# A change to a kernel

A Trainium2 kernel in Tile. Each change is traced through the code before it is run; then its result is given, and at the end why.

## The inputs

From the reference program:

~~~python
D_MODEL = 1024
BATCH = 1
SEQ = 1024
DEPTH = 2
BLOCK = 128
A_HEADS = 8
A_HEAD_DIM = 64
A_WIDTH = A_HEADS * A_HEAD_DIM
DILATED = ((128, 1), (512, 4), (2048, 16))
B_WIDTH = D_MODEL - A_WIDTH
SCONV_WIDTH = 3
IN_SPLITS = (A_WIDTH, A_WIDTH, A_WIDTH, B_WIDTH, B_WIDTH, B_WIDTH)
IN_WIDTH = sum(IN_SPLITS)
RET_HEADS = 4
RET_KDIM = D_MODEL // RET_HEADS
RET_VDIM = 2 * D_MODEL // RET_HEADS
RET_CHUNK = 128
ROPE_BASE = 10000.0
D_FF = 2816
FFN_CONV_WIDTH = 3
EPS = 1e-6
N_EVEN = (DEPTH + 1) // 2
N_ODD = DEPTH // 2
kernel_name = "hybrid_dilated_shortconv_retention_trunk"
_drawn_inputs = setup_inputs
def setup_inputs(seed: int = 0) -> dict:
    key = jax.random.key(seed)
    ks = jax.random.split(key, 24)
    nrm = lambda k, shape, s: jax.random.normal(k, shape, jnp.float32) * s
    gain = lambda k, shape: 1.0 + 0.02 * jax.random.normal(k, shape, jnp.float32)
    D = D_MODEL
    return {
        "x": jax.random.normal(ks[0], (BATCH, SEQ, D), jnp.float32),
        "even_norm": gain(ks[1], (N_EVEN, D)),
        "even_w_in": nrm(ks[2], (N_EVEN, D, IN_WIDTH), D ** -0.5),
        "even_q_gain": gain(ks[3], (N_EVEN, A_HEAD_DIM)),
        "even_k_gain": gain(ks[4], (N_EVEN, A_HEAD_DIM)),
        "even_sconv_w": nrm(ks[5], (N_EVEN, SCONV_WIDTH, B_WIDTH), SCONV_WIDTH ** -0.5),
        "even_w_out": nrm(ks[6], (N_EVEN, A_WIDTH + B_WIDTH, D), (A_WIDTH + B_WIDTH) ** -0.5),
        "odd_norm": gain(ks[7], (N_ODD, D)),
        "ret_wq": nrm(ks[8], (N_ODD, D, RET_HEADS * RET_KDIM), D ** -0.5),
        "ret_wk": nrm(ks[9], (N_ODD, D, RET_HEADS * RET_KDIM), D ** -0.5),
        "ret_wv": nrm(ks[10], (N_ODD, D, RET_HEADS * RET_VDIM), D ** -0.5),
        "ret_wg": nrm(ks[11], (N_ODD, D, RET_HEADS * RET_VDIM), D ** -0.5),
        "ret_gn_gain": gain(ks[12], (N_ODD, RET_HEADS, RET_VDIM)),
        "ret_wo": nrm(ks[13], (N_ODD, RET_HEADS * RET_VDIM, D), (RET_HEADS * RET_VDIM) ** -0.5),
        "ffn_norm": gain(ks[14], (DEPTH, D)),
        "ffn_w_up": nrm(ks[15], (DEPTH, D, 2 * D_FF), D ** -0.5),
        "ffn_conv_w": nrm(ks[16], (DEPTH, FFN_CONV_WIDTH, 2 * D_FF), FFN_CONV_WIDTH ** -0.5),
        "ffn_w_down": nrm(ks[17], (DEPTH, D_FF, D), D_FF ** -0.5),
    }
def setup_inputs(seed=0):
    import zlib
    import numpy as np
    out = dict(_drawn_inputs(seed))
    spreads = {}
    factors = {'even_q_gain': 8.0,
     'even_k_gain': 8.0,
     'odd_norm': 3.258,
     'ret_gn_gain': 6.847,
     'ffn_norm': 2.822}
    for name, (base, spread) in spreads.items():
        noise = np.random.default_rng([zlib.crc32(name.encode()), seed]).standard_normal(out[name].shape)
        drawn = base * np.exp(spread * noise) if base else spread * noise
        out[name] = __import__('jax').numpy.asarray(drawn.astype(out[name].dtype))
    for name, factor in factors.items():
        out[name] = (out[name] * factor).astype(out[name].dtype)
    return out
~~~

## The kernel

This version passes the check below. Parts that the changes do not touch are left out, as marked.

~~~python
from itertools import chain
import numpy as np
import concourse.bass as bass
import concourse.tile as tile
from concourse import mybir
F32 = mybir.dt.float32
F32R = mybir.dt.float32r
AF = mybir.ActivationFunctionType
ALU = mybir.AluOpType
P = 128
T = 1024
D = 1024
NT = T // P
KT = D // P
HALF = 512
DFF = 2816
NFF = DFF // P
AH = 8
EPS = 1e-6
RAW = 5
HL = 7
KH = NFF // 2
AHEAD = 2
LOADS = 4
FILL = (1, 2)
PLAN = "s0 q0 s1 q1 r0 t0 s2 q2 c0 r1 t1 s3 q3 c1 r2 t2 c2 r3 h4 t3 c3 h4"
PLAN_LATE = "t0 c0 s2 q2 t1 s3 q3 c1 r2 t2 c2 r3 t3 h4 c3 h4"
PLAN_DOWN = (
    "a0 d2 a1 d2 a2 d2 a3 d5 A0 A1 b0 b1 B0 B1",
    "d3 t0 c0 d3 t1 c1 d3 h1 d2 b2 A2 B2 b3 h1 t2 c2 h2 A3 B3 t3 c3 h4",
)
SFILL = ((1, 1, 2), (1, 0, 2))
OFILL = ((0, 1, 1, 0), (1, 1, 1, 0))
PAIRS = (((0, 2), (1, 3), (4, 6), (5, 7)), ((0, 4), (1, 5), (2, 6), (3, 7)))
ORDER = tuple(t for p in PAIRS[0] for t in p)
PASSES = ((0, 0), (0, 1), (1, 0))
def _constants():
    ident = np.eye(P, dtype=np.float32)
    delta = np.arange(P)[:, None] - (np.arange(T)[None, :] - (T - P))
# ... lines 40 to 42 left out
    mask = np.where(count > 0, np.log(np.maximum(count, 1)), -1e30).astype(np.float32)
    tri = np.ones((P, HALF), np.float32)
    tri[:, :P] = np.triu(np.ones((P, P), np.float32))
    half = 128
    inv = np.float32(10000.0) ** (-np.arange(half, dtype=np.float32) / np.float32(half))
# ... lines 48 to 51 left out
    for h in range(4):
        lg = np.log1p(-(2.0 ** (-5.0 - h)))
        dq, dk = np.exp(lg * (t - HALF)), np.exp(lg * (HALF - t)) / 16.0
        for i, tab in enumerate((cos * dq, sin * dq, cos * dk, sin * dk)):
            for s in range(2):
                rot[h, s, :, i, :] = tab[:, s * HALF : (s + 1) * HALF]
    return {"c_ident": ident, "c_mask": mask, "c_tri": tri, "c_rot": rot}
def trunk(tc, a):
    nc = tc.nc
    act, dve, pool, pe, sync = nc.scalar, nc.vector, nc.gpsimd, nc.tensor, nc.sync
    PSUM = bass.MemoryType.PSUM
    uid = [0]
    def nm(s):
        uid[0] += 1
        return f"{s}_{uid[0]}"
    class Pool:
        def __init__(self, name, side="left", space=None):
            kw = {} if space is None else {"space": space}
            if space is None:
                kw["reuse_waits"] = "tile"
            self.cm = tc.tile_pool(name=nm(name), bufs=1, side=side, **kw)
            self.p = self.cm.__enter__()
        def tile(self, shape, tag, bufs=1, dt=F32):
            return self.p.tile(shape, dt, tag=tag, name=nm(tag), bufs=bufs)
        def close(self):
            self.cm.__exit__(None, None, None)
    def psum_pool(name):
        return Pool(name, space=PSUM)
    def f(ap):
        return ap.bitcast(F32)
    def split(hi, lo, src, eng=None):
        act.copy(hi, src)
        (eng or pool).tensor_tensor(lo, src, f(hi), ALU.subtract)
    cp = Pool("cp")
    wp = Pool("wp")
    xp = Pool("xp")
    sm = Pool("sm")
    ident = cp.tile([P, P], "ident")
    mhalf = cp.tile([P, 8], "mhalf")
    cols = cp.tile([P, 30], "cols")
    qgain = cp.tile([P, 1], "qgain")
    xb = xp.tile([P, NT, D], "xb")
    def load(src, n=512):
        raw = wp.tile([P, 512], "raw", RAW)
        sync.dma_start(out=raw if n == 512 else raw.rearrange("p (a n) -> p a n", n=n), in_=src)
        return raw
    def hilo(src, into=None, eng=None):
        hl = wp.tile([P, 2, 512], "hl", HL, F32R) if into is None else into
        split(hl[:, 0, :], hl[:, 1, :], src, eng)
        return hl
    def col_block(w, c0, half):
        return load(w[half * 512 : (half + 1) * 512, c0 : c0 + P].rearrange("(a p) n -> p a n", p=P), P)
    def row_block(w, r, c0):
        return load(w[r * P : (r + 1) * P, c0 : c0 + 512])
    def w_cols(w, c0):
        b = [hilo(col_block(w, c0, i)) for i in range(2)]
        return lambda s, k: b[k // 4][:, s, (k % 4) * P : (k % 4 + 1) * P]
    def w_rows(w, r):
        return [hilo(row_block(w, r, hf * 512)) for hf in range(2)]
    def rsqrt_mean(out, ss, n, width):
        pool.tensor_scalar(out, ss, 1.0 / n, EPS, ALU.mult, ALU.add)
        pool.tensor_tensor(out, out, mhalf[:, :width], ALU.pow)
    def row_gains(g, parts):
        for i, t in enumerate(parts):
            sync.dma_start(out=t, in_=g[0:1, i * HALF : (i + 1) * HALF].to_broadcast([P, HALF]))
        return parts
    def inverse_rms(xt, junk):
        ss = sm.tile([P, 1], "ss", 4)
        act.activation(junk, xt, AF.Square, accum_out=ss)
        r = sm.tile([P, 1], "rr", 8)
        rsqrt_mean(r, ss, D, 1)
        return r
    def normed(xt, r, g, xn):
        for i in range(2):
            cs = slice(i * HALF, (i + 1) * HALF)
            dve.scalar_tensor_tensor(xn[:, cs], xt[:, cs], r, g[i], ALU.mult, ALU.mult)
        return xn
    def turn(xn, h, bank):
        pt = bank()
        for k in range(4):
            pe.transpose(pt[:, k * P : (k + 1) * P], xn[:, (4 * h + k) * P : (4 * h + k + 1) * P], ident)
        return pt.rearrange("p (k t) -> p k t", k=4)
    def combine(n, pts, xc, t12, t34):
        ts = slice(n * P, (n + 1) * P)
        b11, b12, b21, b22 = pts
        t1, t2, t3, t4 = (
            t[:, i * HALF : (i + 1) * HALF].rearrange("p (k t) -> p k t", k=4) for t in (t12, t34) for i in range(2)
        )
        def put(b, src, eng):
            split(xc[b][:, 0, :, ts], xc[b][:, 1, :, ts], src, eng)
        act.copy(t4, b12)
# ... lines 143 to 151 left out
    def strassen(w, c1, c2, xc, fp, banks, out, spare=None, lay=0):
        np_ = len(banks)
        width = HALF // np_
        subs = {11: pool, 12: pool, 22: pool} if np_ == 1 else {}
        def product(u, hl, b, first=True):
            for k in range(4):
                for i, (ws, xs) in enumerate(PASSES):
                    pe.matmul(
                        u, hl[:, ws, k * P : (k + 1) * P], xc[b][:, xs, k, cols_],
                        start=(first and k == 0 and i == 0), stop=(k == 3 and i == 2), skip_group_check=True,
                    )
        def half(u, i):
            if lay:
                return u.rearrange("p (b a t) -> p b a t", a=2, b=2)[:, i, ps_ : ps_ + 2 // np_, :]
            return u.rearrange("p (a b t) -> p a b t", a=2, b=2)[:, ps_ : ps_ + 2 // np_, i, :]
        def v(u):
            return u.rearrange("p (a t) -> p a t", t=256)
        def s_tile():
            return fp.tile([P, 512], "s", 3)
        hl = {}
        def weights(name, src, into=None):
            if name not in hl:
                hl[name] = hilo(src, into, subs.get(name, dve))
        for n, bank in enumerate(banks):
            cols_, ps_ = slice(n * width, (n + 1) * width), n
            if n == 0:
# ... lines 178 to 188 left out
                u1, u2 = fp.tile([P, T], "u", 4), fp.tile([P, T], "u", 4)
# ... lines 190 to 226 left out
    def sweep(lhs, ws, tiles, bank, after=None):
        n = len(ws)
        for t in tiles:
            for hf in range(2):
                o = bank()
                for j in range(n):
                    for i, (ls, w) in enumerate(PASSES):
                        pe.matmul(
                            o, lhs[j](ls, t), ws[j][hf][:, w, :],
                            start=(j == 0 and i == 0), stop=(j == n - 1 and i == 2),
                        )
                xs = xb[:, t, hf * 512 : (hf + 1) * 512]
                dve.tensor_tensor(xs, xs, o, ALU.add)
            if after:
                after(t)
            yield
    def run(gen):
        for _ in gen:
            pass
    xtp = Pool("xtp")
    xT = xtp.tile([P, 2, KT, T], "xT", dt=F32R)
    vp = Pool("vp")
    vf = vp.tile([P, NT, HALF], "vf")
    np_ = Pool("nrm", "right")
    w_in = a["even_w_in"][0]
    def load_x(t):
        sync.dma_start(out=xb[:, t, :], in_=a["x"][0, t * P : (t + 1) * P, :])
    load_x(0)
    sync.dma_start(out=ident, in_=a["c_ident"])
    g0 = row_gains(a["even_norm"][0:1], [np_.tile([P, HALF], f"g{i}") for i in range(2)])
    load_x(1)
    r0 = np_.tile([P, P], "r0")
# ... lines 259 to 270 left out
    def sconv(k, j):
        return cols[:, 4 * k + j : 4 * k + j + 1]
    def gncol(h, j):
        return cols[:, 12 + 4 * h + j : 13 + 4 * h + j]
    ps = psum_pool("ps1")
    def n_bank():
        return ps.tile([P, 512], "n", 4)
    def n_rows(t):
        xn = np_.tile([P, D], "xn", 2)
        return normed(xb[:, t, :], inverse_rms(xb[:, t, :], xn), g0, xn)
# ... lines 281 to 293 left out
    dve.tensor_scalar(qgain, cols[:, 28:29], cols[:, 29:30], 0.125, ALU.mult, ALU.mult)
    def natural(w, c0, half, banks):
        for k in range(KT):
            hl = early.pop(0) if early else hilo(row_block(w, k, c0))
            for t in range(4):
                t0 = (half * 4 + t) * P
                for i, (xs, ws) in enumerate(PASSES):
                    pe.matmul(
                        banks[t], xT[:, xs, k, t0 : t0 + P], hl[:, ws, :],
                        start=(k == 0 and i == 0), stop=(k == KT - 1 and i == 2),
                    )
    flip = [0]
    def four_banks():
        flip[0] ^= 1
        return [ps.tile([P, 512], "nu"[flip[0]], 4) for _ in range(4)]
    xq = xb.rearrange("p (c two) d -> p c two d", two=2)
    for isk in (1, 0):
        for half in range(2):
            banks = four_banks()
            natural(w_in, 512 * isk, half, banks)
            for t in range(4):
                tt = half * 4 + t
                sq = np_.tile([P, 512], "sq", 2)
                act.activation(sq, banks[t], AF.Square)
                ss = np_.tile([P, AH], "ss8", 4)
                dve.tensor_reduce(ss, sq.rearrange("p (h d) -> p h d", h=AH), mybir.AxisListType.X, ALU.add)
                r = np_.tile([P, AH], "rr8", 4)
# ... lines 321 to 327 left out
    for half in range(2):
# ... lines 329 to 336 left out
    msk = tp.tile([P, T], "msk")
    sync.dma_start(out=msk, in_=a["c_mask"])
    def halves(w, c0):
        hl = w_cols(w, c0)
        for hf in range(2):
            u = ps.tile([P, 512], "u", 2)
            for k in range(KT):
                for i, (ws, xs) in enumerate(PASSES):
                    pe.matmul(
                        u, hl(ws, k), xT[:, xs, k, hf * 512 : (hf + 1) * 512],
                        start=(k == 0 and i == 0), stop=(k == KT - 1 and i == 2),
                    )
                yield None
            yield slice(hf * 512, (hf + 1) * 512), u
    def gated_conv(c):
        z = tp.tile([P, T], "z")
# ... lines 353 to 368 left out
    def softmax(qk, qb, fill):
        probs = [], []
        for i in (2 * qb, 2 * qb + 1):
            nk = (i + 1) * P
            pr_ = [tp.tile([P, T], "p", 6) for _ in range(2)]
            mx = [None, None]
            for k0 in range(0, nk, 512):
                n = min(512, nk - k0)
                sp = [ps.tile([P, 512], "s", 3) for _ in range(2)]
# ... lines 378 to 384 left out
                for h in range(2):
                    m2 = tp.tile([P, 1], "mx", 8)
                    dve.tensor_tensor_reduce(
                        pr_[h][:, k0 : k0 + n], sp[h][:, :n], msk[:, T - nk + k0 : T - nk + k0 + n], 1.0,
                        -3e38 if mx[h] is None else mx[h], ALU.add, ALU.max, m2,
                    )
                    mx[h] = m2
                fill(1)
            for h in range(2):
                ng = tp.tile([P, 1], "ng", 4)
                dve.tensor_scalar(ng, mx[h], -1.0, None, ALU.mult)
                dn = tp.tile([P, 1], "dn", 4)
                act.activation(pr_[h][:, :nk], pr_[h][:, :nk], AF.Exp, bias=ng, accum_out=dn)
                rd = tp.tile([P, 1], "rd", 4)
                dve.reciprocal(rd, dn)
                dve.tensor_scalar(pr_[h][:, :nk], pr_[h][:, :nk], rd, None, ALU.mult)
                probs[h].append(pr_[h])
        return probs
    def weigh(probs, vh, st, head, qb, fill):
        h0 = head * 64
        pv = ps.tile([P, 256], "pv")
        def product(ph, blocks):
            for kb, col, n in blocks:
                for s in range(2):
                    pe.matmul(
                        pv[:, 256 - n :], vh[:, kb, head].rearrange("p s d -> p (s d)"),
                        ph[:, s, col : col + n], start=(kb == 0 and s == 0), stop=(kb == 2 * qb + 1 and s == 1),
                    )
        held = None
        for kg in range(qb + 1):
            pt = ps.tile([P, 512], "pt", 2)
            last = kg == qb
            blocks = []
            for kb, col, qs in ((2 * kg, 0, (0, 1)), (2 * kg + 1, 256, (1,) if last else (0, 1))):
                for n, q in enumerate(qs):
                    pe.transpose(pt[:, col + n * P : col + (n + 1) * P], probs[q][:, kb * P : (kb + 1) * P], ident)
                blocks.append((kb, col, len(qs) * P))
            w = 384 if last else 512
            ph = tp.tile([P, 2, 512], "ph", 2, dt=F32R)
            act.copy(ph[:, 0, :w], pt[:, :w])
            dve.tensor_tensor(ph[:, 1, :w], pt[:, :w], f(ph[:, 0, :w]), ALU.subtract)
            if held is not None:
                product(*held)
            held = ph, blocks
# ... lines 429 to 431 left out
        tmp = tp.tile([64, 256], "pvt", 2)
        act.copy(tmp, pv[64:128, :])
        dve.tensor_tensor(st[h0 : h0 + 64, qb * 256 : (qb + 1) * 256], pv[0:64, :], tmp, ALU.add)
    def heads(pr, fill):
        qk = tp.tile([P, 2, 2, T], "qk", dt=F32R)
        for half in range(2):
            for s in (1, 0):
                pt = ps.tile([P, 512], "pt", 2)
                for t in range(4):
                    tt = half * 4 + t
                    pe.transpose(pt[:, t * P : (t + 1) * P], xb[:, 2 * pr + s, tt * P : (tt + 1) * P], ident)
                hs = slice(half * 512, (half + 1) * 512)
                if s == 0:
                    act.mul(qk[:, s, 0, hs], pt, qgain)
                    dve.scalar_tensor_tensor(qk[:, s, 1, hs], pt, qgain, f(qk[:, s, 0, hs]), ALU.mult, ALU.subtract)
                else:
                    act.copy(qk[:, s, 0, hs], pt)
                    dve.tensor_tensor(qk[:, s, 1, hs], pt, f(qk[:, s, 0, hs]), ALU.subtract)
                fill(1)
        return qk
    def values(pr):
        vh = tp.tile([P, NT, 2, 2, 64], "vh", dt=F32R)
        vs = vf[:, :, pr * P : (pr + 1) * P].rearrange("p t (h d) -> p t h d", h=2)
        act.copy(vh[:, :, :, 0, :], vs)
        dve.tensor_tensor(vh[:, :, :, 1, :], vs, f(vh[:, :, :, 0, :]), ALU.subtract)
        return vh
    w_out = a["even_w_out"][0]
    mix = {}
    def gather(js, into, src=None):
        for j in js:
            hl = into.tile([P, 2, T], "h" if j == 6 else f"ab{j}", dt=F32R)
            split(hl[:, 0, :], hl[:, 1, :], xb[:, j, :] if src is None else src, dve if j in (1, 5, 0, 6) else None)
            mix[j] = hl
            if src is None:
                load_x(j)
    def project(js, tiles, bank, after=None):
        return sweep(
            [lambda s, t, h=mix[j]: h[:, s, t * P : (t + 1) * P] for j in js],
            [w_rows(w_out, (j // 2) + (4 if j % 2 else 0)) for j in js], tiles, bank, after,
        )
    def u_bank():
        return ps.tile([P, 512], "u", 2)
    def filler():
        for c in range(4):
            while at["heads"] <= c:
                yield
            yield from gated_conv(c)
        while at["values"] < 4 or at["pairs"] < 3:
            yield
        vp.close()
        xtp.close()
        mix["mp"] = Pool("mp")
        mix["ab"] = Pool("ab")
        gather((1, 3, 5, 7, 0, 2, 4), mix["ab"])
        for js in ((1, 3), (5, 7)):
            for _ in project(js, (1, 3, 5, 7, 0, 2, 4, 6), u_bank):
                yield from (None,) * 4
    steps = filler()
    def fill(n):
        for _ in range(n):
            next(steps, None)
    units = [(pr, qb) for pr in range(4) for qb in range(4)]
    st3 = tp.tile([P, T], "st3")
    at = {"heads": 1, "values": 1, "pairs": 0}
    qk, vh = heads(0, lambda n: None), values(0)
    held = softmax(qk, 0, lambda n: None)
    for n, (pr, qb) in enumerate(units):
        probs = held
        out = st3 if pr == 3 else xb[:, 2 * pr, :]
        fill(FILL[0])
        weigh(probs[0], vh, out, 0, qb, fill)
        if n + 1 < len(units):
            pr2, qb2 = units[n + 1]
            if pr2 != pr:
# ... lines 506 to 511 left out
        weigh(probs[1], vh, out, 1, qb, fill)
        if n + 1 < len(units) and pr2 != pr:
            vh = values(pr2)
            at["values"] += 1
            at["pairs"] += 1
    run(steps)
    mp = mix["mp"]
    gather((6,), mp, st3)
    tp.close()
    ps.close()
    ps = psum_pool("ps3")
    def o_bank():
        return ps.tile([P, 512], "o", 4)
    def b_bank():
        return ps.tile([P, 512], "b", 4)
    for js in ((0, 2), (4,)):
        run(project(js, ORDER, o_bank))
    mix["ab"].close()
    wk = Pool("wk")
    xcp = {}
    def open_xc():
        for b in (2, 5, 3, 4, 6, 1, 0):
            xcp[b] = Pool("xc", "right")
    def close_xc(*parts):
        for b in parts:
            xcp[b].close()
    def xc_tiles():
        return [xcp[b].tile([P, 2, 4, HALF], "xc", dt=F32R) for b in range(7)]
    open_xc()
    def u_tile():
        return mp.tile([P, T], "u", 4)
    def h_tile():
        return mp.tile([P, 2, T], "h", dt=F32R)
    class Norming:
        def __init__(self, g, lay=0):
            self.g = row_gains(g, [wk.tile([P, HALF], "g", 2) for _ in range(2)])
            self.pairs = PAIRS[lay]
            self.r, self.rows, self.pts = {}, {}, {}
        def play(self, plan, xc=None, sweep=None, head=None):
            for what, n in plan.split():
                n = int(n)
                if what in "sdh":
                    for _ in range(2 if what == "s" else n):
                        next(head if what == "h" else sweep)
                elif what in "qab":
                    for i in {"q": (0, 1), "a": (0,), "b": (1,)}[what]:
                        t = self.pairs[n][i]
                        self.r[t] = inverse_rms(xb[:, t, :], wk.tile([P, T], "s", 3, mybir.dt.bfloat16))
                elif what in "rAB":
                    for i in {"r": (0, 1), "A": (0,), "B": (1,)}[what]:
                        t = self.pairs[n][i]
                        self.rows[t] = normed(xb[:, t, :], self.r[t], self.g, u_tile())
                elif what == "t":
                    self.pts[n] = [turn(self.rows[t], h, b_bank) for h in range(2) for t in self.pairs[n]]
                else:
                    combine(n, self.pts[n], xc, u_tile(), u_tile())
    def first_block(w, c1, c2, xc, lay=0):
        us = []
        def spare():
            return h_tile().rearrange("p s (a n) -> p (s a) n", a=2)[:, :2, :]
        return strassen(w, c1, c2, xc, Both, (o_bank, b_bank), us, spare, lay), us
    class Both:
        @staticmethod
        def tile(shape, tag, bufs):
            return (mp if tag == "u" else wk).tile(shape, tag, bufs)
    xc = xc_tiles()
    nrm = Norming(a["ffn_norm"][0:1])
    head = first_block(a["ffn_w_up"][0], 0, NFF * P, xc)
    nrm.play(PLAN, xc, project((6,), ORDER, o_bank), head[0])
    dp = Pool("dp", space=bass.MemoryType.DRAM)
    hs = dp.tile([NFF, P, T], "hs")
    ts = dp.tile([KH, P, HALF], "ts")
    def down_steps(w):
        left, right, kept = {}, {}, {}
        pools = [Pool("qa")]
        count = [0]
        def rows(j, k):
            if len(pools) == 1 and k == 3:
                close_xc(6, 4, 3, 5, 2)
                pools.append(Pool("qb"))
            t = pools[-1].tile([P, T], "h", 6 if k < 3 else 2 * KH - 6)
            sync.dma_start(out=t, in_=hs[j * KH + k])
            return t
        def raw():
            return wp.tile([P, HALF], "raw", RAW)
        def rhs(i, j, k):
            return row_block(w, i * KH + k, j * HALF)
        def hl_tile():
            count[0] += 1
            if count[0] % 5 < 3:
                return wp.tile([P, 2, 512], "hl", HL, F32R)
            return mp.tile([P, 2, 512], "u", 4, F32R)
        def both(src, eng=dve):
            return hilo(src, hl_tile(), eng)
        def s_tile():
            return wk.tile([P, HALF], "s", 3)
        def add(o, x, y, op):
            dve.tensor_tensor(o, x, y, op)
            return o
        def load_12(k):
            left[k], right[k] = rows(0, k), rows(1, k)
            return rhs(0, 0, k), rhs(1, 0, k)
        def make_12(k, b11, b21):
            a11, a21, a12, a22 = (t[k][:, i * HALF : (i + 1) * HALF] for t in (left, right) for i in range(2))
            p1 = both(a11), both(b11)
            s1 = kept[k] = pools[k >= 3].tile([P, HALF], "s1", 3 if k < 3 else KH - 3)
            add(s1, a21, a22, ALU.add)
            p2 = both(a12), both(b21)
            add(a21, a11, a21, ALU.subtract)
            return [p1, p2]
        def load_56(k):
            return rhs(0, 0, k), rhs(0, 1, k), rhs(1, 1, k)
        def make_56(k, b11, b12, b22):
            a11, s1 = left[k][:, :HALF], kept[k]
            t1 = add(s_tile(), b12, b11, ALU.subtract)
            p5 = both(s1), both(t1)
            add(s1, s1, a11, ALU.subtract)
            t2 = add(a11, b22, t1, ALU.subtract)
            return [p5, (both(s1), both(t2))]
        def load_37(k):
            return rhs(1, 1, k), rhs(0, 1, k)
        def make_37(k, b22, b12):
            a12, s3 = right[k][:, :HALF], left[k][:, HALF:]
            s4 = add(a12, a12, kept[k], ALU.subtract)
            p3 = both(s4), both(b22)
            t3 = add(s_tile(), b22, b12, ALU.subtract)
            return [p3, (both(s3), both(t3))]
        def quarter(src):
            hl = hl_tile()
            split(hl[:, 0, :256], hl[:, 1, :256], src, dve)
            return hl
        def load_4(k):
            return (rhs(1, 0, k),)
        def make_4(k, b21):
            t4 = left[k][:, :HALF]
            add(t4, b21, t4, ALU.subtract)
            p4 = quarter(right[k][:, HALF : HALF + 256]), both(t4)
            act.dma_start(out=ts[k], in_=t4)
            return [p4]
        def load_4b(k):
            t4, a22 = raw(), raw()
            sync.dma_start(out=t4, in_=ts[k])
            sync.dma_start(out=a22[:, :256], in_=hs[KH + k, :, HALF + 256 : T])
            return t4, a22
        def make_4b(k, t4, a22):
            return [(quarter(a22[:, :256]), both(t4))]
        x, y = [o_bank() for _ in range(4)], [b_bank() for _ in range(4)]
        def product(l, r, banks, cols, start, stop):
            for o, c in zip(banks, cols):
                for i, (ls, ws) in enumerate(PASSES):
                    pe.matmul(
                        o, l[:, ls, c * P : (c + 1) * P], r[:, ws, :],
                        start=(start and i == 0), stop=(stop and i == 2), skip_group_check=True,
                    )
        def evict(banks, t0, j):
            for n, o in enumerate(banks):
                c = xb[:, t0 + n, j * HALF : (j + 1) * HALF]
                dve.tensor_tensor(c, c, o, ALU.add)
        four, two = range(4), range(2)
        groups = (
            (load_12, make_12, [(x, four, True), (y, four, True)], [(y, 0, 0), (x, 0, 0)]),
            (load_56, make_56, [(y, four, True), (x, four, False)], [(y, 4, 1), (x, 0, 1)]),
            (load_37, make_37, [(y, four, False), (x, four, False)], [(y, 0, 1), (x, 4, 1)]),
            (load_4, make_4, [(x[:2], two, False)], [(x[:2], 4, 0)]),
            (load_4b, make_4b, [(x[2:], two, False)], [(x[2:], 6, 0)]),
        )
        steps = [(g, k) for g in range(len(groups)) for k in range(KH)]
        loaded, made = {}, {}
        for n in range(-LOADS, len(steps)):
            m = n + LOADS
            if m < len(steps):
                g, k = steps[m]
                loaded[m] = groups[g][0](k)
            m = n + AHEAD
            if 0 <= m < len(steps):
                g, k = steps[m]
                made[m] = groups[g][1](k, *loaded.pop(m))
            if n >= 0:
                g, k = steps[n]
                for (l, r), (banks, cols, start) in zip(made.pop(n), groups[g][2]):
                    product(l, r, banks, cols, start and k == 0, k == KH - 1)
                if k == KH - 1:
                    for e in groups[g][3]:
                        evict(*e)
                if (g, k) == (3, KH - 1):
                    for p in pools[::-1]:
                        p.close()
            yield
    def ffn(l, xc, head, lay, tail):
        w_up, w_down = a["ffn_w_up"][l], a["ffn_w_down"][l]
        cc = wk.tile([P, 132], "cc")
        cw = a["ffn_conv_w"][l].rearrange("k (j c) -> k j c", c=P)
        def conv_columns():
            rows = u_tile()
            sync.dma_start(out=rows[:88, :P], in_=cw[0:2].rearrange("k j c -> (k j) c"))
            sync.dma_start(out=rows[:44, P : 2 * P], in_=cw[2])
            pc = o_bank()
            pe.transpose(pc[:, :88], rows[:88, :P], ident[:88, :88])
            pe.transpose(pc[:, 88:132], rows[:44, P : 2 * P], ident[:44, :44])
            dve.tensor_copy(cc, pc[:, :132])
        def wcol(k, j):
            return cc[:, 44 * k + j : 44 * k + j + 1]
        def conv(j, us):
            cs = u_tile(), u_tile()
            for jj, u, c in ((NFF + j, us[1], cs[1]), (j, us[0], cs[0])):
                act.mul(c, u, wcol(2, jj))
                for d in (1, 2):
                    dve.scalar_tensor_tensor(c[:, d:], u[:, :-d], wcol(2 - d, jj), c[:, d:], ALU.mult, ALU.add)
            act.activation(cs[0], cs[0], AF.Silu)
            dve.tensor_tensor(cs[0], cs[0], cs[1], ALU.mult)
            return cs[0]
        held = []
        def store():
            for j, h in held:
                act.dma_start(out=hs[j], in_=h)
            held.clear()
        done = [0]
        def advance(n):
            for _ in range(n):
                next(d[0])
            done[0] += n
        def until(g):
            advance(LOADS + g * KH - done[0])
        d = []
        for j in range(NFF):
            us = head[1] if j == 0 else []
            steps = head[0] if j == 0 else strassen(
                w_up, j * P, (NFF + j) * P, xc, Both, ((o_bank, b_bank)[j % 2],), us, lay=lay
            )
            for n, _ in enumerate(steps):
                if n == 2:
                    store()
                if j == NFF - 1 and n >= 3:
                    if n == 3:
                        close_xc(0, 1)
                        d.append(down_steps(w_down))
                    advance(1)
            if j == 0:
                conv_columns()
            held.append((j, conv(j, us)))
        advance(2)
        store()
        tail(until, d[0])
    nxt = {}
    def to_ret(until, down):
        until(3)
        nrm = Norming(a["odd_norm"][0:1], 1)
        nrm.play(PLAN_DOWN[0], sweep=down)
        open_xc()
        nxt["xc"] = xc_tiles()
        nxt["head"] = first_block(a["ret_wq"][0], 0, P, nxt["xc"], 1)
        nrm.play(PLAN_DOWN[1], nxt["xc"], down, nxt["head"][0])
    ffn(0, xc, head, 0, to_ret)
    scr = dp.tile([48, P, T], "scr")
    xc = nxt["xc"]
    pairs = []
    for h in range(4):
        for name, n in (("ret_wq", 2), ("ret_wk", 2), ("ret_wv", 4), ("ret_wg", 4)):
            pairs += [(a[name][0], (h * n + i) * P, name == "ret_wg") for i in range(0, n, 2)]
    def fetch(t, h, i, n, half):
        ts = slice(half * HALF, (half + 1) * HALF)
        sync.dma_start(out=t, in_=scr[h * 12 + i : h * 12 + i + n, :, ts].rearrange("a p t -> p a t"))
        return t
    def table(t, h, half, s):
        sync.dma_start(out=t, in_=a["c_rot"][h, half, :, 2 * s : 2 * s + 2, :])
        return t
    def pair_tile():
        return u_tile().rearrange("p (a t) -> p a t", a=2)
    def fetch_q(h, half):
        q = f(h_tile()).rearrange("p s (a t) -> p s a t", a=2)
        return table(q[:, 0], h, half, 0), fetch(q[:, 1], h, 0, 2, half)
    def fetch_k(h, half):
        return table(rt[0].tile([P, 2, HALF], "tab"), h, half, 1), fetch(pair_tile(), h, 2, 2, half)
    rt = {}
    wo = a["ret_wo"][0]
    def rotate(s, tab, raw):
        u0, u1, cs, sn = raw[:, 0, :], raw[:, 1, :], tab[:, 0, :], tab[:, 1, :]
        dst = rt[1].tile([P, 2, 2, HALF], f"qk{s}", dt=F32R)
        r = rt[0].tile([P, 2, HALF], "kf") if s else pair_tile()
        for i in range(2):
            t = wk.tile([P, HALF], "s", 3)
            dve.tensor_tensor(t, u1, (sn, cs)[i], ALU.mult)
            dve.tensor_tensor(r[:, i, :], u0, (cs, sn)[i], ALU.mult)
            (dve if i == s else pool).tensor_tensor(r[:, i, :], r[:, i, :], t, (ALU.subtract, ALU.add)[i])
        split(dst[:, 0], dst[:, 1], r, dve if s else pool)
        return dst, r
    def values_h(vt, bank=b_bank):
        v = rt[2].tile([P, 2, 4, HALF], "v", dt=F32R)
        for t in range(4):
            pt = bank()
            for c in range(4):
                pe.transpose(pt[:, c * P : (c + 1) * P], vt[:, c, t * P : (t + 1) * P], ident)
            act.copy(v[:, 0, t, :], pt)
            dve.tensor_tensor(v[:, 1, t, :], pt, f(v[:, 0, t, :]), ALU.subtract)
        return v
    SOFF = (0, 512, 896, 1152)
    def scores(q, k):
        sT = rt[3].tile([P, 2, 1280], "sT", dt=F32R)
        for j in range(4):
# ... lines 811 to 818 left out
            t = wk.tile([P, HALF], "s", 3)
            dve.tensor_tensor(t[:, :n], b[:, :n], unit0["tri"][:, :n], ALU.mult)
            split(sT[:, 0, SOFF[j] : SOFF[j] + n], sT[:, 1, SOFF[j] : SOFF[j] + n], t[:, :n], (pool, dve)[j % 2])
        return sT
    def key_rows(kf):
        kn = rt[3].tile([P, 4, HALF], "ky", dt=F32R).rearrange("p t (s d) -> p t s d", s=2)
        for t in range(4):
            pt = b_bank()
            for d in range(2):
                pe.transpose(pt[:, d * P : (d + 1) * P], kf[:, d, t * P : (t + 1) * P], ident)
            act.copy(kn[:, t, 0, :], pt[:, :256])
            dve.tensor_tensor(kn[:, t, 1, :], pt[:, :256], f(kn[:, t, 0, :]), ALU.subtract)
        return kn
    def first_state(kn, v):
        pd = [o_bank(), o_bank()]
        for t in range(4):
            for d in range(2):
# ... lines 836 to 840 left out
        st = rt[3].tile([P, 2, 2, HALF], "st", dt=F32R)
        for d in range(2):
            act.copy(st[:, 0, d, :], pd[d])
            dve.tensor_tensor(st[:, 1, d, :], pd[d], f(st[:, 0, d, :]), ALU.subtract)
        return st
    def outputs(half, q, v, sT, st):
        y = f(rt[3].tile([P, 4, HALF], "ky", dt=F32R))
        for t in range(4):
# ... lines 849 to 852 left out
            for n, (l, r) in enumerate(terms):
                for i, (ls, rs) in enumerate(PASSES):
                    pe.matmul(
                        o, l[:, ls, :], r[:, rs, :], start=(n == 0 and i == 0), stop=(n == len(terms) - 1 and i == 2)
                    )
            bs, mv, r = rt[3].tile([P, 6], "bs", 2), rt[3].tile([P, 2], "mv", 2), sm.tile([P, 1], "rr", 8)
            dve.bn_stats(bs, o)
            dve.bn_aggr(mv, bs)
            rsqrt_mean(r, mv[:, 1:2], 1, 1)
            dve.tensor_scalar(y[:, t, :], o, mv[:, 0:1], r, ALU.subtract, ALU.mult)
            fill(OFILL[half][t])
        return y
    def gated(h, y, gt, last):
        yT = [yp.tile([P, 2, 2, HALF], "ya", dt=F32R)]
        yT.append(
            h_tile().rearrange("p s (c t) -> p s c t", c=2) if last else yp.tile([P, 2, 2, HALF], "yb", dt=F32R)
        )
        for c in range(4):
            pt = b_bank()
            for t in range(4):
                pe.transpose(pt[:, t * P : (t + 1) * P], y[:, t, c * P : (c + 1) * P], ident)
            dve.scalar_tensor_tensor(gt[:, c, :], pt, gncol(h, c), gt[:, c, :], ALU.mult, ALU.mult)
            d = yT[c // 2][:, :, c % 2]
            split(d[:, 0], d[:, 1], gt[:, c, :], (pool, dve)[c % 2])
        return yT
    def wo_sweep(half, h, yT, g, tiles, after=None):
        def lhs(j):
            return lambda s, t: yT[g][:, s, j, (t - 4 * half) * P : (t - 4 * half + 1) * P]
        return sweep(
            [lhs(j) for j in range(2)], [w_rows(wo, h * 4 + 2 * g + j) for j in range(2)], tiles, o_bank, after
        )
    def fetch_v(h, half):
        return fetch(rt[0].tile([P, 4, HALF], "vt"), h, 4, 4, half)
    def fetch_g(h, half):
        return fetch(rt[3].tile([P, 4, HALF], "gt"), h, 8, 4, half)
    unit0 = {}
    def last_block(steps):
        raw_q = fetch_q(0, 0)
        raw_k = fetch(pair_tile(), 0, 2, 2, 0)
        yield next(steps)
        close_xc(0)
        rt[0] = Pool("rt0")
        unit0["v"] = fetch_v(0, 0)
        unit0["tri"] = rt[0].tile([P, HALF], "tri")
        sync.dma_start(out=unit0["tri"], in_=a["c_tri"])
        yield next(steps)
        close_xc(1)
        rt[1] = Pool("rt1")
        unit0["q"] = rotate(0, *raw_q)
        unit0["k"] = rotate(1, table(rt[0].tile([P, 2, HALF], "tab"), 0, 0, 1), raw_k)
        yield next(steps)
        close_xc(6)
        rt[2] = Pool("rt2")
        unit0["vs"] = values_h(unit0["v"], o_bank)
        yield from steps
        close_xc(4, 3, 5, 2)
        rt[3] = Pool("rt3")
    for n, (w, c0, gate) in enumerate(pairs):
        us = [] if n else nxt["head"][1]
        steps = strassen(w, c0, c0 + P, xc, Both, ((b_bank, o_bank)[n % 2],), us, lay=1) if n else nxt["head"][0]
        run(steps if n + 1 < len(pairs) else last_block(steps))
        for i, u in enumerate(us):
            if gate:
                act.activation(u, u, AF.Silu)
            act.dma_start(out=scr[2 * n + i], in_=u)
    yp = Pool("yp")
    units = [(h, half) for h in range(4) for half in range(2)]
    (q, _), (k, kf) = unit0["q"], unit0["k"]
    v, gt = unit0["vs"], fetch_g(0, 0)
    steps = iter(())
    for n, (h, half) in enumerate(units):
        more = n + 1 < len(units)
        sT = scores(q, k)
        fill(SFILL[half][0])
# ... lines 927 to 937 left out
            v = values_h(vt)
        if more:
            run(steps)
        else:
            fill(2)
        yT = gated(h, y, gt, not more)
        if not more:
            run(steps)
            nrm = Norming(a["ffn_norm"][1:2])
            nrm.play("q0 r0 q1 r1")
        if more:
            gt = fetch_g(*units[n + 1])
            tiles = range(4 * half, 4 * half + 4)
            steps = chain(*[wo_sweep(half, h, yT, g, tiles) for g in range(2)])
    run(wo_sweep(half, h, yT, 0, ORDER[4:]))
    for p in (yp, rt[3], rt[2], rt[1], rt[0]):
        p.close()
    open_xc()
    xc = xc_tiles()
    head = first_block(a["ffn_w_up"][1], 0, NFF * P, xc)
    nrm.play(PLAN_LATE, xc, wo_sweep(half, h, yT, 1, ORDER[4:]), head[0])
    def to_out(until, down):
        def put(t, cs=slice(0, D)):
            sync.dma_start(out=a["out"][0, t * P : (t + 1) * P, cs], in_=xb[:, t, cs])
        until(3)
        next(down)
        next(down)
        for t in range(4):
            put(t)
            next(down)
        for t in (6, 7):
            put(t, slice(HALF, D))
        for _ in range(5):
            next(down)
        next(down)
        next(down)
        for t in (4, 5):
            put(t)
        run(down)
        for t in (6, 7):
            put(t, slice(0, HALF))
    ffn(1, xc, head, 0, to_out)
    for p in (ps, dp, wk, mp, sm, xp, wp, cp):
        p.close()
_INS = [
# ... lines 983 to 986 left out
def kernel(**inputs):
# ... lines 988 to 991 left out
    for name, v in [(n, inputs[n]) for n in _INS] + list(_constants().items()):
        v = np.ascontiguousarray(v)
        arrays[f"in_{name}"] = v
        aps[name] = nc.dram_tensor(f"in_{name}", v.shape, mybir.dt.from_np(v.dtype), kind="ExternalInput").ap()
    aps["out"] = nc.dram_tensor("out_0", (1, T, D), F32, kind="ExternalOutput").ap()
# ... lines 997 to 1001 left out
~~~

## The check

Each version is built for the chip and then run in the instruction-level simulator with its race detector on. The run must end, and the outputs must be finite and agree with the reference within bounds. A version can fail by a data race, a semaphore race, a deadlock, NaN or inf, wrong values, a read of memory that it has not written, or a refusal by the build. The simulator fills memory that was never written with NaN and refuses most reads of bytes that still belong to an earlier tile. Tile gives a tile its slot at its first write; tiles of one tag take their slots in the order in which the code first writes them, while other ready work may be reordered; a deadlock over slots is found when the kernel is built. The race detector takes semaphore waits and drains, with what follows from them, as order. Queue order serves between TensorE's matmuls and transposes, except in the row-tile case below; on another engine it does not order a compute instruction's write after an earlier compute instruction's read, whatever the distance. It also counts as data races, when nothing orders them, two engines on one PSUM bank and 32-partition quadrant, reads included; two matmuls from different row tiles of one tiling mode into one bank and quadrant; and two Pool instructions in which different Q7 cores both read or both write the same 16 partitions, the cores being counted from each operand's start partition. A wait on an engine's compute instruction covers its earlier compute instructions. Most reads of SBUF or PSUM bytes last written under another tensor's name are refused, padding included.

## Change 1, to the kernel above

~~~diff
--- before.py
+++ after.py
@@ -23,11 +23,11 @@
 AHEAD = 2
 LOADS = 4
 FILL = (1, 2)
-PLAN = "s0 q0 s1 q1 r0 t0 s2 q2 c0 r1 t1 s3 q3 c1 r2 t2 c2 r3 h4 t3 c3 h4"
-PLAN_LATE = "t0 c0 s2 q2 t1 s3 q3 c1 r2 t2 c2 r3 t3 h4 c3 h4"
+PLAN = "s0 q0 s1 q1 r0 t0 s2 q2 c0 r1 s3 q3 t1 c1 h1 r2 t2 h1 c2 r3 h1 t3 h1 c3 h4"
+PLAN_LATE = "d1 t0 d1 c0 r1 d1 t1 d1 c1 d2 q2 h1 r2 d1 t2 d1 q3 h1 c2 r3 h1 t3 h1 c3 h4"
 PLAN_DOWN = (
-    "a0 d2 a1 d2 a2 d2 a3 d5 A0 A1 b0 b1 B0 B1",
-    "d3 t0 c0 d3 t1 c1 d3 h1 d2 b2 A2 B2 b3 h1 t2 c2 h2 A3 B3 t3 c3 h4",
+    "a0 d2 a1 d2 a2 d2 a3 d2 A0 d3 b0 b1 B0 A1 B1",
+    "d1 t0 d1 c0 d4 t1 c1 d3 h1 d2 b2 A2 B2 b3 h1 t2 c2 h2 A3 B3 t3 c3 h4",
 )
 SFILL = ((1, 1, 2), (1, 0, 2))
 OFILL = ((0, 1, 1, 0), (1, 1, 1, 0))
@@ -459,14 +459,18 @@
     mix = {}
     def gather(js, into, src=None):
         for j in js:
-            hl = into.tile([P, 2, T], "h" if j == 6 else f"ab{j}", dt=F32R)
-            split(hl[:, 0, :], hl[:, 1, :], xb[:, j, :] if src is None else src, dve if j in (1, 5, 0, 6) else None)
+            if j == 4:
+                hl = [mix["mp"].tile([P, T], "u", 5, F32R) for _ in range(2)]
+            else:
+                t = into.tile([P, 2, T], "h" if j == 6 else f"ab{j}", dt=F32R)
+                hl = [t[:, s, :] for s in range(2)]
+            split(*hl, xb[:, j, :] if src is None else src, dve if j in (1, 5, 0, 6) else None)
             mix[j] = hl
             if src is None:
                 load_x(j)
     def project(js, tiles, bank, after=None):
         return sweep(
-            [lambda s, t, h=mix[j]: h[:, s, t * P : (t + 1) * P] for j in js],
+            [lambda s, t, h=mix[j]: h[s][:, t * P : (t + 1) * P] for j in js],
             [w_rows(w_out, (j // 2) + (4 if j % 2 else 0)) for j in js], tiles, bank, after,
         )
     def u_bank():
@@ -524,8 +528,7 @@
         return ps.tile([P, 512], "o", 4)
     def b_bank():
         return ps.tile([P, 512], "b", 4)
-    for js in ((0, 2), (4,)):
-        run(project(js, ORDER, o_bank))
+    run(project((0, 2), ORDER, o_bank))
     mix["ab"].close()
     wk = Pool("wk")
     xcp = {}
@@ -539,7 +542,7 @@
         return [xcp[b].tile([P, 2, 4, HALF], "xc", dt=F32R) for b in range(7)]
     open_xc()
     def u_tile():
-        return mp.tile([P, T], "u", 4)
+        return mp.tile([P, T], "u", 5)
     def h_tile():
         return mp.tile([P, 2, T], "h", dt=F32R)
     class Norming:
@@ -573,11 +576,11 @@
     class Both:
         @staticmethod
         def tile(shape, tag, bufs):
-            return (mp if tag == "u" else wk).tile(shape, tag, bufs)
+            return u_tile() if tag == "u" else wk.tile(shape, tag, bufs)
     xc = xc_tiles()
     nrm = Norming(a["ffn_norm"][0:1])
     head = first_block(a["ffn_w_up"][0], 0, NFF * P, xc)
-    nrm.play(PLAN, xc, project((6,), ORDER, o_bank), head[0])
+    nrm.play(PLAN, xc, project((4, 6), ORDER, o_bank), head[0])
     dp = Pool("dp", space=bass.MemoryType.DRAM)
     hs = dp.tile([NFF, P, T], "hs")
     ts = dp.tile([KH, P, HALF], "ts")
@@ -600,7 +603,7 @@
             count[0] += 1
             if count[0] % 5 < 3:
                 return wp.tile([P, 2, 512], "hl", HL, F32R)
-            return mp.tile([P, 2, 512], "u", 4, F32R)
+            return mp.tile([P, 2, 512], "u", 5, F32R)
         def both(src, eng=dve):
             return hilo(src, hl_tile(), eng)
         def s_tile():
@@ -629,32 +632,35 @@
             t2 = add(a11, b22, t1, ALU.subtract)
             return [p5, (both(s1), both(t2))]
         def load_37(k):
-            return rhs(1, 1, k), rhs(0, 1, k)
-        def make_37(k, b22, b12):
+            return rhs(1, 1, k), rhs(0, 1, k), rhs(1, 0, k)
+        def make_37(k, b22, b12, b21):
             a12, s3 = right[k][:, :HALF], left[k][:, HALF:]
             s4 = add(a12, a12, kept[k], ALU.subtract)
             p3 = both(s4), both(b22)
             t3 = add(s_tile(), b22, b12, ALU.subtract)
-            return [p3, (both(s3), both(t3))]
-        def quarter(src):
-            hl = hl_tile()
-            split(hl[:, 0, :256], hl[:, 1, :256], src, dve)
+            p7 = both(s3), both(t3)
+            t4 = left[k][:, :HALF]
+            add(t4, b21, t4, ALU.subtract)
+            act.dma_start(out=ts[k], in_=t4)
+            return [p3, p7]
+        pair = []
+        def quarter(src, k):
+            if k % 2 == 0:
+                pair.append(wp.tile([P, 2, 512], "hl", HL, F32R))
+            hl = pair[-1][:, :, k % 2 * 256 : k % 2 * 256 + 256]
+            split(hl[:, 0, :], hl[:, 1, :], src, dve)
             return hl
         def load_4(k):
-            return (rhs(1, 0, k),)
-        def make_4(k, b21):
-            t4 = left[k][:, :HALF]
-            add(t4, b21, t4, ALU.subtract)
-            p4 = quarter(right[k][:, HALF : HALF + 256]), both(t4)
-            act.dma_start(out=ts[k], in_=t4)
-            return [p4]
+            return ()
+        def make_4(k):
+            return [(quarter(right[k][:, HALF : HALF + 256], k), hilo(left[k][:, :HALF], None, dve))]
         def load_4b(k):
             t4, a22 = raw(), raw()
             sync.dma_start(out=t4, in_=ts[k])
             sync.dma_start(out=a22[:, :256], in_=hs[KH + k, :, HALF + 256 : T])
             return t4, a22
         def make_4b(k, t4, a22):
-            return [(quarter(a22[:, :256]), both(t4))]
+            return [(quarter(a22[:, :256], k), hilo(t4, None, dve))]
         x, y = [o_bank() for _ in range(4)], [b_bank() for _ in range(4)]
         def product(l, r, banks, cols, start, stop):
             for o, c in zip(banks, cols):
@@ -676,14 +682,15 @@
             (load_4b, make_4b, [(x[2:], two, False)], [(x[2:], 6, 0)]),
         )
         steps = [(g, k) for g in range(len(groups)) for k in range(KH)]
-        loaded, made = {}, {}
+        loaded, made, made_to = {}, {}, [-1]
         for n in range(-LOADS, len(steps)):
             m = n + LOADS
             if m < len(steps):
                 g, k = steps[m]
                 loaded[m] = groups[g][0](k)
-            m = n + AHEAD
-            if 0 <= m < len(steps):
+            while made_to[0] < min(n + AHEAD + (n >= 3 * KH), len(steps) - 1):
+                made_to[0] += 1
+                m = made_to[0]
                 g, k = steps[m]
                 made[m] = groups[g][1](k, *loaded.pop(m))
             if n >= 0:
@@ -863,21 +870,22 @@
             fill(OFILL[half][t])
         return y
     def gated(h, y, gt, last):
-        yT = [yp.tile([P, 2, 2, HALF], "ya", dt=F32R)]
-        yT.append(
-            h_tile().rearrange("p s (c t) -> p s c t", c=2) if last else yp.tile([P, 2, 2, HALF], "yb", dt=F32R)
-        )
+        if last:
+            t = h_tile()
+            yT = [t[:, :, i * HALF : (i + 1) * HALF] for i in range(2)]
+            yT += [u_tile().bitcast(F32R).rearrange("p (s t) -> p s t", s=2) for _ in range(2)]
+        else:
+            yT = [yp.tile([P, 2, 2, HALF], f"y{i}", dt=F32R)[:, :, c] for i in range(2) for c in range(2)]
         for c in range(4):
             pt = b_bank()
             for t in range(4):
                 pe.transpose(pt[:, t * P : (t + 1) * P], y[:, t, c * P : (c + 1) * P], ident)
             dve.scalar_tensor_tensor(gt[:, c, :], pt, gncol(h, c), gt[:, c, :], ALU.mult, ALU.mult)
-            d = yT[c // 2][:, :, c % 2]
-            split(d[:, 0], d[:, 1], gt[:, c, :], (pool, dve)[c % 2])
+            split(yT[c][:, 0], yT[c][:, 1], gt[:, c, :], (pool, dve)[c % 2])
         return yT
     def wo_sweep(half, h, yT, g, tiles, after=None):
         def lhs(j):
-            return lambda s, t: yT[g][:, s, j, (t - 4 * half) * P : (t - 4 * half + 1) * P]
+            return lambda s, t: yT[2 * g + j][:, s, (t - 4 * half) * P : (t - 4 * half + 1) * P]
         return sweep(
             [lhs(j) for j in range(2)], [w_rows(wo, h * 4 + 2 * g + j) for j in range(2)], tiles, o_bank, after
         )
@@ -893,7 +901,7 @@
         close_xc(0)
         rt[0] = Pool("rt0")
         unit0["v"] = fetch_v(0, 0)
-        unit0["tri"] = rt[0].tile([P, HALF], "tri")
+        unit0["tri"] = wk.tile([P, HALF], "g", 2)
         sync.dma_start(out=unit0["tri"], in_=a["c_tri"])
         yield next(steps)
         close_xc(1)
@@ -944,18 +952,17 @@
         if not more:
             run(steps)
             nrm = Norming(a["ffn_norm"][1:2])
-            nrm.play("q0 r0 q1 r1")
+            nrm.play("q0 r0 q1")
         if more:
             gt = fetch_g(*units[n + 1])
             tiles = range(4 * half, 4 * half + 4)
             steps = chain(*[wo_sweep(half, h, yT, g, tiles) for g in range(2)])
-    run(wo_sweep(half, h, yT, 0, ORDER[4:]))
     for p in (yp, rt[3], rt[2], rt[1], rt[0]):
         p.close()
     open_xc()
     xc = xc_tiles()
     head = first_block(a["ffn_w_up"][1], 0, NFF * P, xc)
-    nrm.play(PLAN_LATE, xc, wo_sweep(half, h, yT, 1, ORDER[4:]), head[0])
+    nrm.play(PLAN_LATE, xc, chain(*[wo_sweep(half, h, yT, g, ORDER[4:]) for g in range(2)]), head[0])
     def to_out(until, down):
         def put(t, cs=slice(0, D)):
             sync.dma_start(out=a["out"][0, t * P : (t + 1) * P, cs], in_=xb[:, t, cs])
~~~

### Trace

1. Hunks in order.
- PLAN, PLAN_LATE and PLAN_DOWN are reordered.
- `gather`: j=4 goes to two `mp` tiles of tag "u". `project` indexes `h[s]`.
- (4,) joins (6,) in the sweep inside PLAN.
- `u_tile`, `Both` and `hl_tile` use 5 slots of "u".
- Down: T4 moves into `make_37`, `quarter` packs two k into one "hl", and `made_to` looks 3 ahead in groups 3 and 4.
- `gated`: yT becomes four [P,2,512] views, taken from `yp` tags "y0"/"y1", or from "h" and "u" when last. `wo_sweep` reads `yT[2 * g + j]`.
- `tri` moves to `wk` tag "g".
- Late: r1 moves into PLAN_LATE, and the last unit's two sweeps are chained into it.

2. Plans: do the step counts still agree? PLAN has s0 to s3, 8 `next` calls for 8 tiles. PLAN_LATE has d 1+1+1+1+2+1+1 = 8, for two sweeps of 4 tiles. PLAN_DOWN[0] has 2+2+2+2+3 = 11 and [1] has 1+1+4+3+2 = 11, both as before. `b0 b1` (tiles 4, 5) follow all 11, so the group 3 eviction `(x[:2], 4, 0)` is past. `b2` follows all 22. q2 in PLAN_LATE (tiles 4, 6) follows d6; ORDER[4:] is 4, 6, 5, 7, so g=1 has done 4 and 6 by then. The counts hold.

3. Is the head started before its columns exist? With two banks, `cols_` for n=0 is 0:256, that is c0 and c1, and each plan has c1 before its first h. Four h steps precede c3, as before. The body of `strassen` is partly left out; how many "o" and "hl" tiles its first step holds is not visible and is not guessed at.

4. j=4 in "u": `mix["mp"]` is opened before `gather`. `split(*hl, ...)` writes both tiles in full before `project((4, 6))` reads them. Slots at c0: two for j=4, two rows from r0, two from combine, which is 6 against 5. The r0 rows are released by t0, earlier in the code, so the sixth tile gets a slot. j=4 is released after s3, and that sweep writes no "u". No cycle here.

5. Space, at `open_xc`, in bytes per partition: cp 704, wp 10240+28672, xp 32768, sm 384, mp 8192+20480, wk 10240+544, xc 114688. The sum is 226912. The old code with its 18432-byte rt0 in place of one 16384-byte xc needed 224864, which already passes the 212992 that remains after a descriptor scratch. The active partition is 229376 by the Trainium skill (SBUF page), so 226912 fits if no scratch is reserved. The exact limit is not visible; no refusal follows.

6. Down: is t4 right in `make_37`? `make_56` left `b22 - t1` in `left[k][:, :HALF]`. Of `left` and `right`, `make_37` reads only `left[k][:, HALF:]` and `right[k][:, :HALF]` otherwise, then writes b21 minus it, the old T4. The store to `ts[k]` for k=10 is issued at n=30; `load_4b(0)` comes at n=40, and `ts` is a Tile tile, so the DMA pair is ordered. `load_4` returns `()`, so `make_4(k)` matches. "hl" in groups 3 and 4: at n with k=1, four `hilo` tiles plus pairs (0,1), (2,3), (4,5) make 7 of HL = 7. k=10 reads only the first half of its own pair tile. Good.

7. `tri` in "g": the odd-norm gains were last read in PLAN_DOWN. The last `scores` precedes `Norming(a["ffn_norm"][1:2])`, which may then take its slot.

8. `gated`, not last:
`yT = [yp.tile([P, 2, 2, HALF], f"y{i}", dt=F32R)[:, :, c] for i in range(2) for c in range(2)]`.
How many tiles does this make? The `yp.tile(...)` call stands inside the element expression, so it runs for each (i, c): (0,0), (0,1), (1,0), (1,1). These are four tiles, two of tag "y0" and two of "y1". `Pool.tile` has `bufs=1` by default, so each tag has one slot. Call them A0, B0 (tag y0) and A1, B1 (tag y1). yT[0] is a view of A0 and yT[1] is a view of B0, not the other half of A0.

9. What follows at unit n=0? `split(yT[0]...)` gives A0 the y0 slot. `split(yT[1]...)` is B0's first write and must wait for A0's release, after A0's last reader. The readers of A0 come later in the code: `wo_sweep` with g=0, where `lhs(0)` reads `yT[0]` and `lhs(1)` reads `yT[1]`.

10. Can the sweep drain A0 without B0, given that ready work may be reordered? For g=0, four tiles times two hf make 8 accumulations. Each takes an `o_bank()` ("o", 4 slots), adds the j=0 passes from A0, then the j=1 passes from B0, and is released only after `dve.tensor_tensor(xs, xs, o, ALU.add)`. The j=0 passes of at most four accumulations can run ahead. The fifth needs a bank whose eviction needs j=1, which needs B0 written. B0 needs A0's release, which needs the eighth accumulation's j=0 passes. The cycle is B0 write → A0 release → fifth to eighth banks → evictions → B0 read. Reordering cannot break it, because every edge is a data or slot dependency. Tags y1 form the same cycle with g=1.

11. Could the branch be skipped? `gated(h, y, gt, not more)` has last=False for n = 0 to 6, so it is reached at the first unit.

12. Remaining: the last unit's yT uses one `h_tile` and two distinct `u_tile`s. These are four separate regions, and `yp` may close before its sweeps. At r2 in PLAN_LATE, "u" may want 6 of 5 if the head already holds two; d7 and d8 release yT without needing r2, so that wait can end.

13. Weighing: plan counts, T4, pair packing, `tri` and the j=4 move hold on the printed lines. The doubled `yp.tile` call in `gated` makes a closed cycle over the single y0 slot and the four "o" banks, on every schedule. Forecast: the build finds a deadlock over slots, before any value is computed.

Verdict before the run: it deadlocks (chance of passing: 3 in 100).

### Result

The version deadlocked.

~~~text
DeadlockException: Deadlock detected!
Tile g_3302_17296 (needed by I-17298, InstDMACopy from kernel.py::116) is waiting for a slot of tag 'g' of pool 'wk_1089' (bufs=2); all of that tag's slots are held by g_2623_14010, g_3301_17295.
Tile gt_2707_14446 (needed by I-14447, InstDMACopy from kernel.py::780) is waiting for a slot of tag 'gt' of pool 'rt3_2645' (bufs=1); all of that tag's slots are held by gt_2647_14182.
Tile raw_2800_14872 (needed by I-14873, InstDMACopy from kernel.py::96) is waiting for a slot of tag 'raw' of pool 'wp_2' (bufs=5); all of that tag's slots are held by raw_2722_14483, raw_2792_14852, raw_2794_14857, raw_2796_14862, raw_2798_14867.
Tile hl_2723_14485 (needed by I-14486, InstTensorCopy from kernel.py::83) is waiting for a slot of tag 'hl' of pool 'wp_2' (bufs=7); all of that tag's slots are held by hl_2709_14450, hl_2711_14455, hl_2713_14460, hl_2715_14465, hl_2717_14470, hl_2719_14475, hl_2721_14480.
Tile y0_2700_14411 (needed by I-14428, InstTensorCopy from kernel.py::83) is waiting for a slot of tag 'y0' of pool 'yp_2646' (bufs=1); all of that tag's slots are held by y0_2699_14410.
Tile y1_2702_14413 (needed by I-14444, InstTensorCopy from kernel.py::83) is waiting for a slot of tag 'y1' of pool 'yp_2646' (bufs=1); all of that tag's slots are held by y1_2701_14412.
Tile tab_2912_15388 (needed by I-15389, InstDMACopy from kernel.py::783) is waiting for a slot of tag 'tab' of pool 'rt0_2621' (bufs=1); all of that tag's slots are held by tab_2830_15024.
Tile kf_2834_15031 (needed by I-15034, InstTensorTensor from kernel.py::801) is waiting for a slot of tag 'kf' of pool 'rt0_2621' (bufs=1); all of that tag's slots are held by kf_2740_14559.
Tile o_2754_14626 (needed by I-14627, InstMatmult from kernel.py::234) is waiting for a slot of tag 'o' of pool 'ps3_1064' (bufs=4); all of that tag's slots are held by o_2733_14533, o_2734_14541, o_2748_14589, o_2749_14597.
[cut]
~~~

## Trying a fix

Steps 8 to 10 found it: y0_2700 waits for the single y0 slot held by y0_2699, y1_2702 for y1_2701, and o_2754 for four held banks. A repair can allocate once per i and take both c views from it, without extra space.

~~~diff
--- before.py
+++ after.py
@@ -876,5 +876,6 @@
             yT += [u_tile().bitcast(F32R).rearrange("p (s t) -> p s t", s=2) for _ in range(2)]
         else:
-            yT = [yp.tile([P, 2, 2, HALF], f"y{i}", dt=F32R)[:, :, c] for i in range(2) for c in range(2)]
+            ys = [yp.tile([P, 2, 2, HALF], f"y{i}", dt=F32R) for i in range(2)]
+            yT = [t[:, :, c] for t in ys for c in range(2)]
         for c in range(4):
             pt = b_bank()
~~~

Each unit then writes one y0 and one y1 tile, and the previous unit's sweeps, run before `gated`, release them without needing the new ones. `yp` keeps 16384 bytes per partition. The hidden risk is PLAN_LATE: after the first h1, any head banks, four "hl" tiles of g=1 and the wanted "u" tiles (six against 5 if the head already holds two) meet d7 and d8, and part of `strassen` is left out. The printed dependencies let those sweeps drain, so a pass is likely. Chance of passing: 82 in 100.

The patched version passed the check.

The run confirms that the slot cycle is gone, and no second fault shows in the check; the patched version was not run on a chip. The patch cures the fault and gives up neither an overlap nor a part of the change. The forecast's "Each unit then writes one y0 and one y1 tile" holds for the first seven units; the last takes "h" and "u" tiles. Its worry about PLAN_LATE leaned on left-out lines of `strassen`.

## Why change 1 failed

By the check's rule a tile takes its slot at its first write, so a second tile of a one-slot tag waits for the last reader of the first. No single matmul here reads both tiles, but the first tile's last reader stands behind the second tile's write: the fifth accumulation of the sweep needs one of the four "o" banks, and a bank is freed only after `j=1` passes that read the second tile. Before the change, each call of `gated` with `last` false requested `ya` and `yb` once, the halves were views of them, and `run(steps)` issued the earlier unit's remaining readers before that call.

On a chip. The build stops while the instructions are being ordered, so no program exists and nothing reaches a chip.

The trace in hindsight. The forecast of the trace was right, and steps 8 to 10 decided it. Step 3 left open what the left-out lines of `strassen` hold, the "6 of 5" remark in step 12 depends on them, and step 5 left the space limit open. The patched version keeps the new plans, five "u" slots, `tri` in "g" and the pair packing, so its pass settles those doubts for the check as a whole, though no run tested one of those hunks alone.

To carry over. When a tile call moves into a comprehension or a loop, count how often it runs against the tag's `bufs`. If one slot must serve two tiles, check whether any use of the first, directly or through other slots, has to wait for the write of the second.
